# A change to a kernel

A Trainium2 kernel in raw Bass. Each change is traced through the code before it is run; then its result is given, and at the end why.

## The inputs

From the reference program:

~~~python
D_MODEL = 1024
BATCH = 1
SEQ = 512
DEPTH = 2
N_MEM = 256
GROUP_WIDTH = 512
D_MIX = 4 * GROUP_WIDTH
NORM_EPS = 1e-6
RET_HEADS = 4
RET_HEAD_DIM = 128
RET_CHUNK = 128
ROPE_BASE = 10000.0
SSD_HEADS = 8
SSD_HEAD_DIM = 64
SSD_GROUPS = 2
SSD_STATE = 128
SSD_CONV = 4
SSD_CHUNK = 128
SSD_BC = SSD_GROUPS * SSD_STATE
SSD_CONV_DIM = GROUP_WIDTH + 2 * SSD_BC
SSD_NORM_GROUP = GROUP_WIDTH // SSD_GROUPS
DT_MIN = 1e-3
DT_MAX = 1e-1
A_INIT_MIN = 1.0
A_INIT_MAX = 16.0
SB_HEADS = 4
SB_HEAD_DIM = 128
SB_BLOCK = 128
MEM_HEADS = 4
MEM_HEAD_DIM = 128
IN_SIZES = (GROUP_WIDTH, GROUP_WIDTH, GROUP_WIDTH, GROUP_WIDTH,
            SSD_CONV_DIM, GROUP_WIDTH, SSD_HEADS,
            GROUP_WIDTH, GROUP_WIDTH, GROUP_WIDTH, GROUP_WIDTH,
            GROUP_WIDTH, GROUP_WIDTH)
D_IN = sum(IN_SIZES)
D_FF = 2816
D_POOL = 256
POOL_WINDOWS = (2, 4, 8, 16)
POOL_GROUP = D_POOL // len(POOL_WINDOWS)
D_CONV = 256
CONV_WIDTH = 3
NA_HEADS = 8
NA_HEAD_DIM = 64
GRID_W = 64
def setup_inputs(seed=0):
    out = dict(first_inputs(seed))
    for name, value in second_inputs(seed + 1).items():
        if name != "x":
            out[name + "_2"] = value
    return out
def setup_inputs(seed=0):
    import zlib
    import numpy as np
    out = dict(_drawn_inputs(seed))
    spreads = {}
    factors = {'d_skip': 4.763,
     'ssd_norm_g': 3.315,
     'mem_norm_g': 8.0,
     'pool_scale_2': 2.943,
     'rpb_2': 8.0}
    for name, (base, spread) in spreads.items():
        noise = np.random.default_rng([zlib.crc32(name.encode()), seed]).standard_normal(out[name].shape)
        drawn = base * np.exp(spread * noise) if base else spread * noise
        out[name] = jnp.asarray(drawn.astype(out[name].dtype))
    for name, factor in factors.items():
        out[name] = (out[name] * factor).astype(out[name].dtype)
    return out
~~~

## The kernel

This version passes the check below. Parts that the changes do not touch are left out, as marked.

~~~python
from contextlib import ExitStack
from itertools import chain
import numpy as np
import concourse.bass as bass
from concourse import mybir
F32 = mybir.dt.float32
F32R = mybir.dt.float32r
ALU = mybir.AluOpType
ACT = mybir.ActivationFunctionType
AX = mybir.AxisListType
P = 128
DEPTH = 2
SEQ = 512
D = 1024
TILES = SEQ // P
# ... lines 16 to 22 left out
EPS = 1e-6
# ... lines 24 to 29 left out
KB = 4
BC = 512
# ... lines 32 to 38 left out
SUMMED = 2
# ... lines 40 to 42 left out
PRODUCTS = 7
# ... lines 44 to 118 left out
def build(nc, x_in, mem_in, stream, const0, const1, const2, rows1, conv1, w_dt, ln_rows, pool_w, cols2, rpb, sel_in, out):
# ... lines 120 to 124 left out
    with ctx:
        def sb(name, shape, dt=F32, on=ctx):
            return on.enter_context(nc.sbuf_tensor(name, shape, dt))
# ... lines 128 to 136 left out
        raw = sb("raw", [P, 2, KB, BC])
        w_hi = sb("w_hi", [P, 2, KB, BC], F32R)
        w_lo = sb("w_lo", [P, 2, KB, BC], F32R)
        with ExitStack() as over:
            sb("below_rs", [P, BELOW_RS], on=over)
            rs_v = sb("rs_v", [P, 16], on=over)
# ... lines 143 to 150 left out
        tB = sb("tB", [P, 4, 512], on=one)
        mix = sb("mix", [P, 4, 512], on=one)
# ... lines 153 to 229 left out
        I = ident[:, 0:P]
        G = ctx.enter_context(nc.psum_tensor("G", [P, 4, 512], F32))
        A = ctx.enter_context(nc.psum_tensor("A", [P, 4, 512], F32))
# ... lines 233 to 236 left out
        hi_done = sem("hi_done")
        lo_done = sem("lo_done")
        blk_used = sem("blk_used")
        g_done = [sem(f"g_done{i}") for i in range(3)]
        g_free = [sem(f"g_free{i}") for i in range(4)]
# ... lines 242 to 262 left out
        S = stage
# ... lines 264 to 271 left out
        def _(sp):
# ... lines 273 to 280 left out
            class Q:
                ring, split, free = 0, 0, [1, 2]
# ... lines 283 to 285 left out
            def slot_free():
                sp.wait_ge(lo_done, Q.free[Q.ring % 2])
# ... lines 288 to 290 left out
            def ring(b):
                slot_free()
                load(raw[:, Q.ring % 2], b, raw_in[Q.ring % 2])
                taken(Q.split)
                Q.split += 1
            def pieces(b, a0, a1):
                slot_free()
                sp.dma_start(raw[:, Q.ring % 2, :, :].rearrange("p (o k) n -> p o (k n)", o=2),
                             stream[b:b + 2].rearrange("o p n -> p o n")[:, :, a0:a1]).then_inc(raw_in[Q.ring % 2], 16)
# ... lines 300 to 354 left out
        def _(pe):
            mm = nc.tensor.matmul
            pe.sem_inc(blk_used, 2)
            class Pos:
                pair, off, ubase, u = 0, 0, 0, 0
                turn = 0
                held = {}
            def gemm_steps(kbs, jobs, operand_ready=None, fine=False):
                c = 0
                for b, nk in enumerate(kbs):
                    s = (Pos.off + Pos.turn) % 2
                    pe.wait_ge(lo_done, 2 * Pos.pair + Pos.off + 3)
                    if operand_ready:
                        operand_ready(c + nk)
                    for n, (bank, emits) in enumerate(jobs):
                        if b == 0:
                            pe.wait_ge(g_free[bank], Pos.ubase + Pos.u + 1)
# ... lines 372 to 392 left out
            def results_read():
                for bank in range(4):
                    pe.wait_ge(g_free[bank], Pos.ubase + Pos.u + 1)
# ... lines 396 to 454 left out
            def gemm_token_halves(jobs, ready, turn_second):
# ... lines 456 to 460 left out
                for p in range(2):
                    for b in range(2):
                        s = (Pos.off + Pos.turn + b) % 2
                        if p == 0:
                            pe.wait_ge(lo_done, 2 * Pos.pair + Pos.off + b + 3)
                        ready(p, b)
                        for n, (bank, emits) in enumerate(jobs[p]):
                            if bank not in met:
                                pe.wait_ge(g_free[bank], Pos.ubase + Pos.u + 1)
# ... lines 470 to 508 left out
            def gemm_last_half(kbs, order, hi, lo, between, third=False, ready=lambda emit: emit):
# ... lines 510 to 515 left out
                for i, (b, t, k0, k1) in enumerate(order):
                    s = (Pos.off + Pos.turn + b) % 2
                    wh, wl = (w3_hi, w3_lo) if third and b == len(kbs) - 1 else (w_hi[:, s], w_lo[:, s])
                    if first[b] == i:
                        pe.wait_ge(lo_done, 2 * Pos.pair + Pos.off + b + 3)
                    if b == 0:
                        pe.wait_ge(g_free[t], Pos.ubase + Pos.u + 1)
# ... lines 523 to 731 left out
            def last_out():
# ... lines 733 to 739 left out
                pe.wait_ge(S["tr_lo"], base + TILES)
# ... lines 741 to 744 left out
            for l in range(DEPTH):
                Pos.l = l
                more = l + 1 < DEPTH
# ... lines 748 to 803 left out
            def products(units):
                for k in range(PRODUCTS):
                    s, a = (Pos.off + Pos.turn) % 2, BANKS[k]
                    pe.wait_ge(lo_done, 2 * Pos.pair + Pos.off + 3)
                    for i in range(2):
                        if k < 2:
                            pe.wait_ge(g_free[a + i], Pos.ubase + Pos.u + 1)
# ... lines 811 to 813 left out
                        for u in range(units):
# ... lines 815 to 818 left out
                            mm(o, hi, w_hi[:, s, u, :], start=new, stop=False, skip_group_check=True)
                            mm(o, hi, w_lo[:, s, u, :], start=False, stop=False, skip_group_check=True)
                            last = mm(o, lo, w_hi[:, s, u, :], start=False, stop=end, skip_group_check=True)
# ... lines 822 to 834 left out
            def pool_mixer():
                results_read()
# ... lines 837 to 852 left out
            def neighbourhood():
# ... lines 854 to 865 left out
                def turn(i):
# ... lines 867 to 886 left out
                for q in range(len(combos) // 2 + 1):
# ... lines 888 to 890 left out
                    if q:
                        turn(2 * q - 2)
                    advance(c_h, C_H_STEPS[q][0])
                    if q:
                        turn(2 * q - 1)
# ... lines 896 to 899 left out
            for l in range(DEPTH):
                Pos.l = l
                Pos.pair, Pos.off = l * (SPLITS2 // 2) + DEPTH * BLOCK1 // 2, 0
                Pos.ubase, Pos.u = l * UNITS2 + DEPTH * UNITS1, 0
# ... lines 904 to 934 left out
        def _(act):
            fn = nc.scalar.activation
            for i in range(4):
                act.sem_inc(g_free[i], 1)
            act.dma_start(ident[:, :], const0).then_inc(const_in, 16)
            class Pos:
                pair, off, end, ubase, u = 0, 0, 0, 0, 0
                turn = 0
# ... lines 943 to 945 left out
            def landed_raw():
                ring = 2 * Pos.pair + Pos.off - Pos.fewer
                act.wait_ge(raw_in[ring % 2], (ring // 2 + 1) * 16)
                return ring % 2
            def link(ins):
                N.ch += 1
                ins.then_inc(S["act_chain"], 1)
                act.wait_ge(S["act_chain"], N.ch)
            def split(nk=KB, ahead=0):
                r, s = landed_raw(), (Pos.off + Pos.turn) % 2
                act.wait_ge(blk_used, 2 * Pos.pair + Pos.off + 1 - ahead)
                fn(w_hi[:, s, 0:nk, :], raw[:, r, 0:nk, :], ACT.Copy).then_inc(hi_done, 1)
                Pos.off += 1
            def split_half(i, ahead):
                r, s = (2 * Pos.pair + Pos.off - Pos.fewer) % 2, (Pos.off + Pos.turn) % 2
                if i == 0:
                    landed_raw()
                    act.wait_ge(blk_used, 2 * Pos.pair + Pos.off + 1 - ahead)
                ins = fn(w_hi[:, s, 2 * i:2 * i + 2, :], raw[:, r, 2 * i:2 * i + 2, :], ACT.Copy)
                if i == 0:
                    ins.then_inc(S["half_hi"], 1)
                else:
                    ins.then_inc(hi_done, 1)
                    Pos.off += 1
            def split_third():
                r = landed_raw()
                fn(w3_hi[:, :, :], raw[:, r, 0:2, :], ACT.Copy).then_inc(hi_done, 1)
                Pos.off += 1
                Pos.turn = 1 - Pos.turn
# ... lines 975 to 982 left out
            def done(bank):
                if bank < 3:
                    act.wait_ge(g_done[bank], Pos.ubase + Pos.u + 1)
                else:
                    act.wait_ge(blk_used, 2 * Pos.pair + Pos.end + 2)
            def evac4(dst, func=ACT.Copy, src=None, scale=1.0):
                def go():
                    for b in range(4):
                        done(b)
                        fn(dst(b), src(b) if src else G[:, b, :], func, scale=scale).then_inc(g_free[b], 1)
# ... lines 993 to 995 left out
            def gate_out(blocks):
                evac4(lambda b: tB[:, b, :], ACT.Silu)()
                next_unit(blocks)
            def tr_hi(dst, tiles, groups, first=0):
                for t in range(first, first + tiles):
# ... lines 1001 to 1005 left out
            def rsqrt(n, at=0, preload=True):
                N.rs += 1
                if preload:
                    act.preload_act_table_set(LN_EXP)
                act.wait_ge(S["rs_in"], N.rs)
                link(fn(rs_t[:, at:at + n], rs_v[:, at:at + n], ACT.Ln))
                fn(rs_r[:, at:at + n], rs_t[:, at:at + n], ACT.Exp, scale=-0.5).then_inc(S["rs_out"], 1)
            def normed(L, t):
                rsqrt(1, t, preload=False)
# ... lines 1015 to 1030 left out
            def layer_norm(L, bias_rows=None):
                inner, ahead = L < 3 * DEPTH - 1, L % 3 != 1
                if not inner:
                    for t in range(TILES):
                        rsqrt(1, t, preload=False)
                    Pos.u += 1
                    return
                if ahead:
                    split(ahead=1)
# ... lines 1040 to 1043 left out
                if not ahead:
                    split()
                if ahead:
                    split_half(0, 1)
                normed_operand(L, 0, (0, 1))
                if ahead:
# ... lines 1050 to 1057 stand in the diff
                normed_operand(L, 1)
                Pos.end += 2
            def mem_attention():
                for q in range(TILES):
                    if q == 1:
                        split()
# ... lines 1064 to 1078 left out
                tr_hi(mixT_hi, TILES, 1)
            def stick():
                act.preload_act_table_set(LN_EXP)
                flat = A[:, :, :].rearrange("p b n -> p (b n)")
                parts = (slice(512, 1280), slice(0, 512))
# ... lines 1084 to 1102 left out
                tr_hi(mixT_hi, TILES, 1)
            def silu_conv(buf, base):
# ... lines 1105 to 1110 left out
                def silu(b):
                    act.wait_ge(g_free[b], Pos.ubase + Pos.u + 2)
# ... lines 1113 to 1123 left out
            def ssd():
# ... lines 1125 to 1138 left out
                fn(small[:, 8, :], small[:, 9, :], ACT.Exp).then_inc(S["dt_ex"], 1)
                split()
                next_unit(2)
                for c in range(TILES):
                    if c == 1:
                        split()
# ... lines 1145 to 1157 stand in the diff
            act.wait_ge(landed["mem0_in"], 16)
            act.dma_start(x[:, :, :], x_in.rearrange("a (t p) d -> p (a t) d", p=P)).then_inc(x_loaded, 16)
            act.dma_start(cst[:, :], const1).then_inc(const1_in, 16)
            T, K2 = (4, 4), (4, 4)
            for l in range(DEPTH):
                Pos.l = l
                more = l + 1 < DEPTH
                keys = evac4(lambda b: mk[:, b, :], src=lambda b: G[:, b, 256:512])
                values = evac4(lambda b: tA[:, b // 2, (b % 2) * 256:(b % 2) * 256 + 256], src=lambda b: G[:, b, 0:256])
                if l == 0:
                    Pos.pair, Pos.off, Pos.end, Pos.ubase, Pos.u = 0, 0, 2, 0, 0
                    for t in range(2):
                        fn(xn[:, t, :], mem_t[:, t, :], ACT.Square, accum_out=rs_v[:, 8 + t:9 + t]).then_inc(S["m_square"], 1)
                    rsqrt(2, 8, preload=False)
# ... lines 1172 to 1176 left out
                    for t in range(TILES):
                        if t:
                            act.wait_ge(S["x_square"], t)
                        fn(junk, x[:, t, :], ACT.Square, accum_out=rs_v[:, t:t + 1]).then_inc(S["x_square"], 1)
                    rsqrt(4, preload=False)
# ... lines 1182 to 1190 left out
                else:
                    Pos.pair, Pos.off, Pos.end, Pos.ubase, Pos.u = l * (BLOCK1 // 2), 6, 6, l * UNITS1, 2
                unit(evac4(lambda b: fA[:, b, :]), K2)
                mem_attention()
                def queries_and_swaps():
                    evac4(lambda b: fA[:, b, :])()
                    for b in range(4):
                        act.wait_ge(g_free[b], Pos.ubase + Pos.u + 2)
                    for heads, place, name in ((fA, tB[:, :, :], "swap_q"), (fB, xn[:, :, :], "swap_k")):
# ... lines 1200 to 1211 left out
                rsqrt(16)
                split()
                tr_hi(mixT_hi, TILES, 1)
# ... lines 1215 to 1227 left out
                if more:
                    param(act, l, "mem_in")
                    for t in range(2):
                        fn(xn[:, t, :], mem_s[:, t, :], ACT.Square, accum_out=rs_v[:, 8 + t:9 + t]).then_inc(S["mem_sq"], 1)
                    rsqrt(2, 8, preload=False)
                    tr_hi(xT_hi, 2, 2, 2)
                    rsqrt(8, preload=False)
                    split()
                    keys()
                    next_unit(1)
                    tr_hi(mixT_hi, 2, 1)
# ... lines 1239 to 1245 stand in the diff
                next_unit(1)
                def square_y(t):
                    if t:
                        act.wait_ge(S["y_sq"], so_far(l, "y_sq") + t)
                    if t == 3 and more:
                        act.wait_ge(S["x_sq"], so_far(l, "x_sq") + 2)
                    act.wait_ge(g_free[t], Pos.ubase + Pos.u + 2)
                    fn(junk, y_acc[:, t, :], ACT.Square, accum_out=rs_v[:, 10 + t:11 + t]).then_inc(S["y_sq"], 1)
                def square_x(t):
# ... lines 1255 to 1258 left out
                    fn(junk, x[:, t, :], ACT.Square, accum_out=rs_v[:, t:t + 1]).then_inc(S["x_sq"], 1)
# ... lines 1260 to 1262 left out
                rsqrt(2, 10, preload=False)
                square_y(2)
                if more:
# ... lines 1266 to 1268 left out
                    rsqrt(2, 0, preload=False)
                    square_y(3)
                    rsqrt(2, 12, preload=False)
# ... lines 1272 to 1279 left out
                    rsqrt(2, 2, preload=False)
                    tr_hi(xT_hi, 2, 2, 2)
                else:
                    tr_hi(xT_hi, 2, 2)
                    square_y(3)
                    rsqrt(2, 12, preload=False)
# ... lines 1286 to 1288 left out
                assert Pos.off == BLOCK1 + (6 if more else 2) and Pos.u == UNITS1 + 2 * more
            def split_summed(source):
                s = (Pos.off + Pos.turn) % 2
                act.wait_ge(blk_used, 2 * Pos.pair + Pos.off + 1)
                fn(w_hi[:, s, :, :], source, ACT.Copy).then_inc(hi_done, 1)
                Pos.off += 1
            def ffn(L, bias_rows=None):
                for n, units in enumerate(FF_PARTS):
                    for u in range(units):
# ... lines 1298 to 1302 left out
                        for i in range(2):
                            done(i)
                            act.wait_ge(g_free[2 + i], Pos.ubase + Pos.u + 1)
                            fn(work[:, i * 512:i * 512 + 512], G[:, i, :], ACT.Silu).then_inc(g_free[i], 1)
                        if n < SUMMED:
                            act.wait_ge(g_free[2], Pos.ubase + Pos.u + 2)
# ... lines 1309 to 1316 left out
                            act.wait_ge(g_free[3], Pos.ubase + Pos.u + 2)
# ... lines 1318 to 1320 left out
                        else:
                            for i in range(2):
                                act.wait_ge(g_free[2 + i], Pos.ubase + Pos.u + 2)
# ... lines 1324 to 1333 left out
                    if n < SUMMED:
# ... lines 1335 to 1340 left out
                        split_summed(raw[:, 1])
                        act.wait_ge(t3_sum, 32 * (N.parts + 1))
                        split_summed(raw[:, 0])
# ... lines 1344 to 1361 left out
            for l in range(DEPTH):
# ... lines 1363 to 1365 left out
                Pos.ubase, Pos.u = l * UNITS2 + DEPTH * UNITS1, 0
# ... lines 1367 to 1372 left out
                def ub():
                    for b in range(2):
                        done(b)
                        param(act, Pos.l, "shift_in", 16, 16)
                        fn(work[:, b * 512:b * 512 + 512], G[:, b, :], ACT.Copy).then_inc(g_free[b], 1)
                    for b in range(2):
                        done(2 + b)
                        fn(gate_b[:, b * 512:b * 512 + 512], G[:, 2 + b, :], ACT.Copy).then_inc(g_free[2 + b], 1)
# ... lines 1381 to 1415 left out
                def half_hi(i, part):
                    c = slice(32 * part, 32 * part + 32)
# ... lines 1418 to 1420 left out
                def split_part(k):
                    r, s = (2 * Pos.pair + Pos.off - Pos.fewer) % 2, (Pos.off + Pos.turn) % 2
# ... lines 1423 to 1425 left out
                    ins = fn(w_hi[:, s, k, :], raw[:, r, k, :], ACT.Copy)
                    if k < KB - 1:
                        ins.then_inc(S["na_w"], 1)
                    else:
                        ins.then_inc(hi_done, 1)
                        Pos.off += 1
                for i in range(len(combos) + 4):
# ... lines 1433 to 1440 left out
                    if i in (26, 28):
                        b = (i - 26) // 2
                        done(b)
                        fn(z_in(b), G[:, b, :], ACT.Copy).then_inc(g_free[b], 1)
# ... lines 1445 to 1457 left out
        def _(dve):
            tt, ts, stt = nc.vector.tensor_tensor, nc.vector.tensor_scalar, nc.vector.scalar_tensor_tensor
            dve.sem_inc(lo_done, 2)
            class Pos:
                pair, off, end, ubase, u = 0, 0, 0, 0, 0
                turn = 0
# ... lines 1464 to 1466 left out
            def ring():
                return (2 * Pos.pair + Pos.off - Pos.fewer) % 2
            def link(ins):
                N.ch += 1
                ins.then_inc(S["dve_chain"], 1)
                dve.wait_ge(S["dve_chain"], N.ch)
            def split(nk=KB):
                r, s = ring(), (Pos.off + Pos.turn) % 2
                dve.wait_ge(hi_done, 2 * Pos.pair + Pos.off + 1)
# ... lines 1476 to 1481 stand in the diff
                    N.halves += 1
                    dve.wait_ge(S["half_hi"], N.halves)
                else:
                    dve.wait_ge(hi_done, 2 * Pos.pair + Pos.off + 1)
                k = slice(2 * i, 2 * i + 2)
                ins = tt(w_lo[:, s, k, :], raw[:, r, k, :], w_hi[:, s, k, :].bitcast(F32), ALU.subtract)
                if i == 1:
                    ins.then_inc(lo_done, 1)
                    Pos.off += 1
            def split_third():
                dve.wait_ge(hi_done, 2 * Pos.pair + Pos.off + 1)
                tt(w3_lo[:, :, :], raw[:, ring(), 0:2, :], w3_hi[:, :, :].bitcast(F32),
                   ALU.subtract).then_inc(lo_done, 1)
                Pos.off += 1
                Pos.turn = 1 - Pos.turn
# ... lines 1497 to 1504 left out
            def done(bank):
                if bank < 3:
                    dve.wait_ge(g_done[bank], Pos.ubase + Pos.u + 1)
# ... lines 1508 to 1511 left out
            def results_read():
                for bank in range(4):
                    dve.wait_ge(g_free[bank], Pos.ubase + Pos.u + 1)
            def tr_lo(dst_hi, dst_lo, tiles, groups, first=0):
                for t in range(first, first + tiles):
                    for g in range(groups):
                        dve.wait_ge(S["tr_hi"], N.tr + 1)
                        tt(dst_lo[:, 4 * g:4 * g + 4, t * P:t * P + P], A[:, N.tr % 4, :].rearrange("p (c t) -> p c t", c=4),
                           dst_hi[:, 4 * g:4 * g + 4, t * P:t * P + P].bitcast(F32), ALU.subtract).then_inc(S["tr_lo"], 1)
                        N.tr += 1
            def rsqrt(n, scale, eps, at=0):
                ts(rs_v[:, at:at + n], rs_v[:, at:at + n], scale, eps, ALU.mult, ALU.add).then_inc(S["rs_in"], 1)
                newton(n, at)
            def newton(n, at=0):
                v, r, t = rs_v[:, at:at + n], rs_r[:, at:at + n], rs_t[:, at:at + n]
                N.rs += 1
                dve.wait_ge(S["rs_out"], N.rs)
                link(tt(t, r, r, ALU.mult))
                link(tt(t, t, v, ALU.mult))
                link(ts(t, t, -0.5, 1.5, ALU.mult, ALU.add))
                link(tt(r, r, t, ALU.mult))
# ... lines 1533 to 1536 left out
            def mem_attention():
                for q in range(TILES):
# ... lines 1539 to 1545 left out
                    ts(small[:, 0, 0:4], small[:, 2, 0:4], -SCALE, None, ALU.mult).then_inc(S["m_nb"], 1)
# ... lines 1547 to 1551 left out
                    m = mix[:, q, :].rearrange("p (h n) -> p h n", h=4)
                    tt(m, A[:, 0, :].rearrange("p (h n) -> p h n", h=4), heads(small[:, 3, 0:4]),
                       ALU.mult).then_inc(S["m_y"], 1)
                dve.wait_ge(S["m_y"], so_far(l, "m_y") + TILES)
                next_unit(2)
                mixed()
            def gated(t):
                dve.wait_ge(g_free[t], Pos.ubase + Pos.u + 1)
                tt(mix[:, t, :], mix[:, t, :], tB[:, t, :], ALU.mult).then_inc(S["tr_src"], 1)
            def low(t):
                dve.wait_ge(S["tr_hi"], N.tr + 1)
                tt(mixT_lo[:, :, t * P:t * P + P], A[:, N.tr % 4, :].rearrange("p (c t) -> p c t", c=4),
                   mixT_hi[:, :, t * P:t * P + P].bitcast(F32), ALU.subtract).then_inc(S["tr_lo"], 1)
                N.tr += 1
            def mixed(prepare=None, split_at=TILES - 1):
                for t in range(TILES):
# ... lines 1568 to 1572 left out
                for t in range(TILES):
                    low(t)
            def add_out(half, first=False, banks=range(4)):
                for b in banks:
# ... lines 1577 to 1582 left out
                    ins.then_inc(g_free[b], 1)
            def mean_square(name, count, n, at):
                dve.wait_ge(S[name], so_far(l, name) + count)
                ts(rs_v[:, at:at + n], rs_v[:, at:at + n], 1.0 / D, EPS, ALU.mult, ALU.add).then_inc(S["rs_in"], 1)
            def added(t):
                done(t)
                o = y_acc[:, t, 512:1024]
                tt(o, o, G[:, t, :], ALU.add).then_inc(g_free[t], 1)
            def weighed(t):
                dve.wait_ge(g_free[t], Pos.ubase + Pos.u + 2)
# ... lines 1593 to 1603 left out
                nc.vector.sem_inc(S["tr_src"], 2)
            def last_out(finish, gated_squares):
                if more:
                    for t in range(TILES):
                        finish(t)
                    split()
                    next_unit(1)
                    low(0)
                    low(1)
                    split()
# ... lines 1614 to 1624 stand in the diff
                    low(3)
                add_out(0)
                next_unit(1)
                split()
                added(0)
                added(1)
# ... lines 1631 to 1634 left out
                newton(2, 10)
                x_sum(0)
                x_sum(1)
                if more:
# ... lines 1639 to 1646 left out
                    newton(2, 0)
# ... lines 1648 to 1652 left out
                    newton(2, 12)
# ... lines 1654 to 1657 left out
                    newton(2, 2)
# ... lines 1659 to 1662 left out
                else:
# ... lines 1664 to 1670 left out
                    newton(2, 12)
# ... lines 1672 to 1676 left out
            def retention():
                dve.wait_ge(const1_in, 16)
                for i in range(8):
# ... lines 1680 to 1682 left out
                    swapped = tB[:, i, :] if i < 4 else xn[:, (i - 4) // 2, i % 2 * 512:i % 2 * 512 + 512]
# ... lines 1684 to 1702 left out
                for c in range(TILES):
# ... lines 1704 to 1710 left out
                    nc.vector.tensor_copy(mix[:, c, :], A[:, 1, :]).then_inc(S["r_yu"], 1)
# ... lines 1712 to 1721 left out
                    for h in range(HEADS):
                        ins = nc.vector.bn_stats(stats[:, 4 * c + h, :], mix[:, c, h * P:h * P + P])
# ... lines 1724 to 1727 left out
                ts(rs_v[:, 0:16], mean_var[:, :, 1], EPS, None, ALU.add).then_inc(S["rs_in"], 1)
                newton(16)
                def prepare(t):
                    m = mix[:, t, :].rearrange("p (h n) -> p h n", h=4)
                    link(tt(m, m, heads(mean_var[:, 4 * t:4 * t + 4, 0]), ALU.subtract))
# ... lines 1733 to 1735 left out
            def stick():
                flat = A[:, :, :].rearrange("p b n -> p (b n)")
                parts = (slice(512, 1280), slice(0, 512))
                for h in range(HEADS):
                    if h == 3:
                        split()
                    for n, c in enumerate(parts):
# ... lines 1743 to 1750 left out
                        tt(flat_lo[:, c], sB[:, c], hi.bitcast(F32), ALU.subtract).then_inc(S["s_sp"], 1)
# ... lines 1752 to 1754 left out
                    nc.vector.tensor_copy(mix[:, :, h * P:h * P + P],
# ... lines 1756 to 1762 left out
            def conv_in(buf, base):
                split()
                param(dve, Pos.l, "conv_in")
                for b in range(4):
# ... lines 1767 to 1773 left out
                    ins.then_inc(g_free[b], 1)
# ... lines 1775 to 1778 left out
            def ssd():
# ... lines 1780 to 1800 left out
                link(ts(small[:, 5, :], A[:, 2, 32:64], -1.0, None, ALU.mult))
                tt(small[:, 9, :], small[:, 5, :], small[:, 4, :], ALU.subtract).then_inc(S["dt_sub"], 1)
                add_out(1, banks=(0, 1))
                for c in range(TILES):
# ... lines 1805 to 1812 left out
                                          A[:, 2, 0:256]).then_inc(S["x_tc"], 1)
                dve.wait_ge(S["x_tc"], so_far(l, "x_tc") + 8)
                def weighted(c):
                    f2 = fA[:, c, :].rearrange("p (h n) -> p h n", n=64)
                    link(tt(f2, tA[:, c, :].rearrange("p (h n) -> p h n", n=64), per_head(dl[:, 8 * c:8 * c + 8]), ALU.mult))
# ... lines 1818 to 1826 stand in the diff
                                                            scalar=0.0, op0=ALU.mult, op1=ALU.add,
                                                            accum_out=rs_v[:, 2 * c + g:2 * c + g + 1]))
                def finish(c):
                    for g in range(2):
                        o = mix[:, c, g * 256:g * 256 + 256]
                        ins = stt(out=o, in0=o, scalar=rs_r[:, 2 * c + g:2 * c + g + 1],
                                  in1=row[:, SSD_G + g * 256:SSD_G + g * 256 + 256], op0=ALU.mult, op1=ALU.mult)
                    ins.then_inc(S["tr_src"], 1)
                dve.wait_ge(S["dt_ex"], so_far(l, "dt_ex") + 3)
                weighted(0)
                for c in range(TILES):
                    if c == 1:
# ... lines 1839 to 1861 stand in the diff
                    for g in range(2):
                        ins = tt(sB[:, 1024 + g * 512:1536 + g * 512].rearrange("p (h n) -> p h n", n=P),
                                 sB[:, g * 512:g * 512 + 512].rearrange("p (h n) -> p h n", n=P),
# ... lines 1865 to 1870 stand in the diff
                        dve.wait_ge(S["d_sc"], so_far(l, "d_sc") + c + 1)
                        tt(part.rearrange("p (h n) -> p h n", n=64), A[:, 0, :].rearrange("p (h n) -> p h n", n=64),
                           per_head(small[:, 6, 8 * c:8 * c + 8]), ALU.mult).then_inc(S["d_in"], 1)
# ... lines 1874 to 1881 stand in the diff
                        s3 = state[:, :].rearrange("p (h n) -> p h n", n=64)
                        link(tt(s3, s3, per_head(small[:, 7, 8 * c:8 * c + 8]), ALU.mult))
                        tt(state[:, :], state[:, :], A[:, 1, :], ALU.add).then_inc(S["d_st"], 1)
                    if c:
                        dve.wait_ge(S["d_in"], so_far(l, "d_in") + c + 1)
                        link(tt(m, m, part, ALU.add))
                    if c < 3:
# ... lines 1889 to 1910 stand in the diff
            for l in range(DEPTH):
                Pos.l = l
                more = l + 1 < DEPTH
                if l == 0:
                    Pos.pair, Pos.off, Pos.end, Pos.ubase, Pos.u = 0, 0, 2, 0, 0
                    dve.wait_ge(S["m_square"], 2)
                    ts(rs_v[:, 8:10], rs_v[:, 8:10], 1.0 / D, EPS, ALU.mult, ALU.add).then_inc(S["rs_in"], 1)
                    newton(2, 8)
# ... lines 1919 to 1928 left out
                    ts(rs_v[:, 0:4], rs_v[:, 0:4], 1.0 / D, EPS, ALU.mult, ALU.add).then_inc(S["rs_in"], 1)
                    newton(4)
                    dve.wait_ge(x_loaded, 16)
                    param(dve, l, "pre_g_in")
                    for t in range(TILES):
# ... lines 1934 to 1943 left out
                else:
                    Pos.pair, Pos.off, Pos.end, Pos.ubase, Pos.u = l * (BLOCK1 // 2), 6, 6, l * UNITS1, 2
# ... lines 1946 to 1964 left out
                tt(wdt_lo[:, :, :], wdt[:, :, :], wdt_hi[:, :, :].bitcast(F32), ALU.subtract).then_inc(S["wdt_l"], 1)
# ... lines 1966 to 1968 left out
                assert Pos.off == BLOCK1 + (6 if more else 2) and Pos.u == UNITS1 + 2 * more
            def add_half(scale, half, keep=False, tiles=range(4)):
                def go():
                    for b in tiles:
# ... lines 1973 to 1978 left out
                        ins.then_inc(g_free[b], 1)
                        if keep:
                            dve.wait_ge(g_free[b], Pos.ubase + Pos.u + 2)
                            nc.vector.bn_stats(stats[:, 2 * b + half, :], o)
                return go
            def second_half(t, scale):
                done(t)
                o = x[:, t, 512:1024]
                if scale == 1.0:
                    ins = tt(o, o, G[:, t, :], ALU.add)
                else:
                    ins = stt(out=o, in0=o, scalar=scale, in1=G[:, t, :], op0=ALU.mult, op1=ALU.add)
                ins.then_inc(g_free[t], 1)
# ... lines 1992 to 1999 stand in the diff
                ts(rs_v[:, 2:4], mean_var[:, 2:4, 1], eps, None, ALU.add).then_inc(S["rs_in"], 1)
            def last_scaled():
                newton(2, 2)
                stt(out=nmx[:, 0, 2:4], in0=mean_var[:, 2:4, 0], scalar=-1.0, in1=rs_r[:, 2:4],
                    op0=ALU.mult, op1=ALU.mult).then_inc(S["ln_bias"], 2)
            def measured(t, scale, eps):
                second_half(t, scale)
                second_stats(t)
                link(nc.vector.bn_aggr(mean_var[:, t, :], stats[:, 2 * t:2 * t + 2, :].rearrange("p a b -> p (a b)")))
                ts(rs_v[:, t:t + 1], mean_var[:, t, 1:2], eps, None, ALU.add).then_inc(S["rs_in"], 1)
            def scaled(t):
                newton(1, t)
                stt(out=nmx[:, 0, t:t + 1], in0=mean_var[:, t, 0:1], scalar=-1.0, in1=rs_r[:, t:t + 1],
                    op0=ALU.mult, op1=ALU.mult).then_inc(S["ln_bias"], 1)
            def low_parts(L, pair, banks):
                for bank in banks:
                    dve.wait_ge(S["v_hi"], 8 * L + 4 * pair + bank + 1)
                    part = slice(2 * bank, 2 * bank + 2), slice(256 * pair, 256 * pair + 256)
                    tt(xT_lo[:, part[0], part[1]], xT_f[:, part[0], part[1]],
                       xT_hi[:, part[0], part[1]].bitcast(F32), ALU.subtract).then_inc(S["v_lo"], 1)
# ... lines 2020 to 2025 left out
            def result(t, parts):
                link(stt(out=x[:, t, :], in0=x[:, t, :], scalar=mean_var[:, t, 0:1], in1=lnr[:, 0, :],
                         op0=ALU.subtract, op1=ALU.mult))
                newton(1, t)
# ... lines 2030 to 2032 left out
            def layer_norm(L, scale, eps):
                inner, ahead = L < 3 * DEPTH - 1, L % 3 != 1
                if not inner:
                    param(dve, L // 3, "ln_in", L % 3 + 1, 3)
                    for t in range(TILES):
                        measured(t, scale, eps)
                        result(t, (slice(0, 512), slice(512, 1024)) if t == 3 else (slice(0, 1024),))
                    Pos.u += 1
                    return
                for t in (0, 1):
                    measured(t, scale, eps)
                    scaled(t)
                    if ahead and t == 0:
                        split()
                if ahead:
                    split_half(0)
                else:
                    split()
                low_parts(L, 0, (0,))
                if ahead:
                    second_half(2, scale)
# ... lines 2054 to 2069 stand in the diff
                s = (Pos.off + Pos.turn) % 2
                dve.wait_ge(hi_done, 2 * Pos.pair + Pos.off + 1)
                tt(w_lo[:, s, :, :], source, w_hi[:, s, :, :].bitcast(F32), ALU.subtract).then_inc(lo_done, 1)
                Pos.off += 1
            def low_h(u, a, b, source):
                N.ff += 1
                dve.wait_ge(S["ff_hi"], N.ff)
                tt(hs[:, u, 1, a:b, :], source.rearrange("p (a t) -> p a t", a=b - a), hs[:, u, 0, a:b, :].bitcast(F32),
                   ALU.subtract).then_inc(S["ff_lo"], 1)
            def sums_of_h(u):
                dve.wait_ge(g_free[2], Pos.ubase + Pos.u + 2)
                dve.wait_ge(g_free[3], Pos.ubase + Pos.u + 2)
                h11, h21, h12, h22 = (work[:, 1024 + i * 256:1280 + i * 256] for i in range(4))
                s1, s2, s3, s4 = (work[:, i * 256:i * 256 + 256] for i in range(4))
                tt(s3, h11, h21, ALU.subtract)
                link(tt(s1, h22, h21, ALU.subtract))
                link(stt(out=s2, in0=s1, scalar=-1.0, in1=h11, op0=ALU.mult, op1=ALU.subtract))
                stt(out=s4, in0=s2, scalar=-1.0, in1=h12, op0=ALU.mult, op1=ALU.subtract).then_inc(S["ff_sum"], 1)
            def first_weight_sum():
# ... lines 2089 to 2092 left out
                tt(raw[:, 1], raw[:, 1], raw[:, 0], ALU.add).then_inc(S["w_sum"], 1)
            def second_weight_sum():
                dve.wait_ge(raw2_in[1], 32 * (N.parts + 1))
                dve.wait_ge(S["w_sum"], 2 * N.parts + 1)
                tt(raw2[:, 0], raw[:, 1], raw2[:, 1], ALU.add).then_inc(S["w_sum"], 1)
            def read_product(k, n, tiles=(0, 1), blocks_ahead=0):
                half, col = QUARTER[k]
                op = ALU.add if SIGN[k] > 0 else ALU.subtract
                for i in tiles:
# ... lines 2102 to 2114 left out
            def ffn(L, before=None):
                for n, units in enumerate(FF_PARTS):
                    for u in range(units):
# ... lines 2118 to 2123 left out
                        for i in range(2):
                            done(2 + i)
                            dve.wait_ge(g_free[i], Pos.ubase + Pos.u + 2)
                            ins = tt(work[:, 1024 + i * 512:1536 + i * 512], work[:, i * 512:i * 512 + 512],
                                     G[:, 2 + i, :], ALU.mult)
                            ins.then_inc(g_free[2 + i], 1)
# ... lines 2130 to 2143 left out
                        elif n < SUMMED:
                            low_h(u, 1, 3, work[:, 1536:2048])
                        else:
                            for i in range(2):
                                N.ff += 1
                                dve.wait_ge(S["ff_hi"], N.ff)
                                tt(h_lo[:, 2 * u + i, :], work[:, 1024 + i * 512:1536 + i * 512],
                                   h_hi[:, 2 * u + i, :].bitcast(F32), ALU.subtract).then_inc(S["ff_lo"], 1)
# ... lines 2152 to 2157 left out
                    if n < SUMMED:
                        split_summed(raw2[:, 1])
                        read_product(2, n)
                        split_summed(raw[:, 1])
                        read_product(3, n)
                        split_summed(raw[:, 0])
# ... lines 2164 to 2179 left out
            for l in range(DEPTH):
# ... lines 2181 to 2183 left out
                Pos.ubase, Pos.u = l * UNITS2 + DEPTH * UNITS1, 0
# ... lines 2185 to 2207 left out
                for ch in range(2):
                    dve.wait_ge(S["y2h"], so_far(l, "y2h") + ch + 1)
                    stt(out=y2_lo[:, 4 + ch, :], in0=A[:, 2 + ch, :], scalar=col2[:, ch, 3:4], in1=y2_hi[:, 4 + ch, :].bitcast(F32),
                        op0=ALU.mult, op1=ALU.subtract).then_inc(S["y2l"], 1)
# ... lines 2212 to 2228 left out
                def normed(i):
# ... lines 2230 to 2234 left out
                    ts(w, w, nmx[:, 3, i:i + 1], None, ALU.mult).then_inc(S["n_pn"], 1)
                def half_lo(i, part):
                    c = slice(32 * part, 32 * part + 32)
                    dve.wait_ge(S["n_oo"], so_far(l, "n_oo") + 2 * i + part + 1)
                    tt(y2_lo[:, i, :].rearrange("p (r c) -> p c r", c=GRID_W)[:, c],
                       qp[:, i, :].rearrange("p (c r) -> p c r", r=NA_R)[:, c],
                       y2_hi[:, i, :].bitcast(F32).rearrange("p (r c) -> p c r", c=GRID_W)[:, c],
                       ALU.subtract).then_inc(S["n_ol"], 1)
                def split_part(k):
                    r, s = ring(), (Pos.off + Pos.turn) % 2
                    if k < KB - 1:
                        dve.wait_ge(S["na_w"], so_far(l, "na_w") + k + 1)
                    else:
                        dve.wait_ge(hi_done, 2 * Pos.pair + Pos.off + 1)
                    ins = tt(w_lo[:, s, k, :], raw[:, r, k, :], w_hi[:, s, k, :].bitcast(F32), ALU.subtract)
                    if k == KB - 1:
                        ins.then_inc(lo_done, 1)
# ... lines 2252 to 2262 left out
                for b in range(2):
                    done(2 + b)
                    dve.wait_ge(g_free[b], Pos.ubase + Pos.u + 2)
                    tt(z[b], z[b], G[:, 2 + b, :], ALU.mult).then_inc(g_free[2 + b], 1)
                Pos.u, Pos.end = Pos.u + 1, Pos.end + 2
                split()
                results_read()
                for b in range(2):
                    o = conv_out[:, b * 512:b * 512 + 512]
                    gb = gate_b[:, b * 512:b * 512 + 512]
                    link(ts(o, z[b], col2[:, b, 1:2], None, ALU.mult))
# ... lines 2274 to 2276 left out
                for ch in range(2):
                    dve.wait_ge(S["y2h"], so_far(l, "y2h") + ch + 3)
                    tt(y2_lo[:, 6 + ch, :], gate_b[:, ch * 512:ch * 512 + 512], y2_hi[:, 6 + ch, :].bitcast(F32),
                       ALU.subtract).then_inc(S["y2l"], 1)
# ... lines 2281 to 2286 left out
        def _(pool):
# ... lines 2288 to 2301 left out
            def sums_of_weights(l, f, part):
# ... lines 2303 to 2305 left out
                ring = split - l * (SPLITS2 - RING2) - (PRODUCTS - 4) * (SUMMED * f + part)
                pool.wait_ge(half_in[0], 32 * p + 32)
                pool.wait_ge(raw_in[0], (ring // 2 + 2) * 16)
                add_from(raw[:, 0], b + 2, 1, t3_sum)
                pool.wait_ge(lo_done, split + 5)
# ... lines 2311 to 2314 left out
            for l in range(DEPTH):
# ... lines 2316 to 2335 left out
                for c in range(TILES):
                    pool.wait_ge(S["x_tc"], so_far(l, "x_tc") + 2 * c + 1)
                    nc.gpsimd.tensor_tensor(mix[:, c, :].rearrange("p (h n) -> p h n", n=64),
# ... lines 2339 to 2348 left out
            for l in range(DEPTH):
# ... lines 2350 to 2361 left out
                pool.wait_ge(lo_done, DEPTH * BLOCK1 + l * SPLITS2 + 2 * sum(FF_PARTS[0:SUMMED]) + SUMMED * PRODUCTS + 2)
# ... lines 2363 to 2380 left out
    def add(w, col, rows=None):
# ... lines 2382 to 2451 left out
~~~

## The check

Each version is built for the chip and then run in the instruction-level simulator with its race detector on. The run must end, and the outputs must be finite and agree with the reference within bounds. A version can fail by a data race, a semaphore race, a deadlock, NaN or inf, wrong values, a read of memory that it has not written, or a refusal by the build. The simulator fills memory that was never written with NaN and refuses most reads of bytes that still belong to an earlier tile.

## Change 1, to the kernel above

~~~diff
--- before.py
+++ after.py
@@ -1050,8 +1050,11 @@
                     split_half(1, 1)
                 else:
                     split()
+                if not ahead:
+                    rsqrt(2, 2, preload=False)
                 normed_operand(L, 0, (2, 3))
-                rsqrt(2, 2, preload=False)
+                if ahead:
+                    rsqrt(2, 2, preload=False)
                 scale_normed(L, 2)
                 scale_normed(L, 3)
                 Pos.u += 1
@@ -1145,13 +1148,17 @@
                     if c == 3:
                         gate_out(2 if Pos.l + 1 < DEPTH else 1)
                         act.preload_act_table_set(LN_EXP)
-                        split()
-                        if l + 1 == DEPTH:
+                        if l + 1 < DEPTH:
+                            split()
+                        else:
                             for k in range(6):
+                                if k == 4:
+                                    split()
                                 v = slice(k % 2 * 256, k % 2 * 256 + 256)
                                 act.wait_ge(S["d_gm"], k // 2 + 1)
                                 fn(tA[:, k // 2, v], mix[:, k // 2, v], ACT.Square,
                                    accum_out=rs_v[:, k:k + 1]).then_inc(S["d_gs"], 1)
+                            rsqrt(6, preload=False)
                     act.wait_ge(S["d_t"], so_far(l, "d_t") + c + 1)
                     fn(sB[:, 0:1024], sB[:, 0:1024], ACT.Exp).then_inc(S["d_e"], 1)
             act.preload_act_table_set(LN_EXP)
@@ -1239,7 +1246,6 @@
                     split()
                     tr_hi(mixT_hi, 2, 1, 2)
                 else:
-                    rsqrt(6, preload=False)
                     tr_hi(mixT_hi, 2, 1)
                     rsqrt(2, 6, preload=False)
                     tr_hi(mixT_hi, 2, 1, 2)
@@ -1476,6 +1482,14 @@
                 tt(w_lo[:, s, 0:nk, :], raw[:, r, 0:nk, :], w_hi[:, s, 0:nk, :].bitcast(F32),
                    ALU.subtract).then_inc(lo_done, 1)
                 Pos.off += 1
+            def low_half(i):
+                r, s = ring(), (Pos.off + Pos.turn) % 2
+                dve.wait_ge(hi_done, 2 * Pos.pair + Pos.off + 1)
+                k = slice(2 * i, 2 * i + 2)
+                ins = tt(w_lo[:, s, k, :], raw[:, r, k, :], w_hi[:, s, k, :].bitcast(F32), ALU.subtract)
+                if i == 1:
+                    ins.then_inc(lo_done, 1)
+                    Pos.off += 1
             def split_half(i):
                 r, s = ring(), (Pos.off + Pos.turn) % 2
                 if i == 0:
@@ -1614,11 +1628,9 @@
                     low(2)
                     low(3)
                 else:
-                    low(0)
+                    low(1)
                     gated_squares(3)
                     ts(rs_v[:, 6:8], rs_v[:, 6:8], 1.0 / 256, EPS, ALU.mult, ALU.add).then_inc(S["rs_in"], 1)
-                    low(1)
-                    finish(2)
                     newton(2, 6)
                     finish(3)
                     low(2)
@@ -1818,9 +1830,18 @@
                     if c < 3:
                         link(tt(sA[:, c * 512:c * 512 + 512].rearrange("p (h n) -> p h n", n=64), f2,
                                 per_head(small[:, 8, 8 * c:8 * c + 8]), ALU.mult))
+                def gated_early(c):
+                    dve.wait_ge(g_free[c], Pos.ubase + Pos.u + (1 if c == 2 else 2))
+                    m = mix[:, c, :]
+                    ins = tt(m, m, tB[:, c, :], ALU.mult)
+                    if more:
+                        link(ins)
+                    else:
+                        ins.then_inc(S["d_gm"], 1)
                 def gated_squares(c):
                     m = mix[:, c, :]
-                    link(tt(m, m, tB[:, c, :], ALU.mult))
+                    if c == 3:
+                        link(tt(m, m, tB[:, c, :], ALU.mult))
                     for g in range(2):
                         v = m[:, g * 256:g * 256 + 256]
                         link(nc.vector.tensor_tensor_reduce(out=tA[:, c, g * 256:g * 256 + 256], in0=v, in1=v, scale=1.0,
@@ -1839,23 +1860,21 @@
                         split()
                     if c == 3:
                         next_unit(2 if more else 1)
-                        if not more:
-                            results_read()
-                            for k in range(3):
-                                tt(mix[:, k, :], mix[:, k, :], tB[:, k, :], ALU.mult).then_inc(S["d_gm"], 1)
+                        results_read()
+                        gated_early(2)
                     t = sB[:, 0:1024].rearrange("p (h n) -> p h n", n=P)
                     dve.wait_ge(S["d_bc"], so_far(l, "d_bc") + c + 1)
                     tt(t, A[:, 0:2, :].rearrange("p b (h n) -> p (b h) n", n=P),
                        heads(small[:, 4, 8 * c:8 * c + 8], 8), ALU.subtract).then_inc(S["d_sub"], 1)
+                    if c == 3 and not more:
+                        dve.wait_ge(S["d_gs"], 6)
+                        ts(rs_v[:, 0:6], rs_v[:, 0:6], 1.0 / 256, EPS, ALU.mult, ALU.add).then_inc(S["rs_in"], 1)
                     dve.wait_ge(S["d_sub"], so_far(l, "d_sub") + c + 1)
                     tt(t, t, c1v("upto_neg").unsqueeze(1).to_broadcast([P, 8, P]), ALU.min).then_inc(S["d_t"], 1)
-                    if c == 3:
-                        split()
-                        if more:
-                            results_read()
-                        else:
-                            dve.wait_ge(S["d_gs"], 6)
-                            ts(rs_v[:, 0:6], rs_v[:, 0:6], 1.0 / 256, EPS, ALU.mult, ALU.add).then_inc(S["rs_in"], 1)
+                    if c == 3 and more:
+                        low_half(0)
+                    elif c == 3:
+                        newton(6)
                     dve.wait_ge(S["d_e"], so_far(l, "d_e") + c + 1)
                     if c:
                         dve.wait_ge(S["d_y"], so_far(l, "d_y") + c)
@@ -1865,6 +1884,9 @@
                                  A[:, 2, g * P:g * P + P].unsqueeze(1).to_broadcast([P, 4, P]), ALU.mult)
                     ins.then_inc(S["d_sc"], 1)
                     m, part = mix[:, c, :], sB[:, 0:512]
+                    if c == 2:
+                        gated_early(0)
+                        gated_early(1)
                     dve.wait_ge(S["d_kv"], so_far(l, "d_kv") + c + 1)
                     dve.wait_ge(S["d_skip"], so_far(l, "d_skip") + c + 1)
                     if c:
@@ -1874,8 +1896,8 @@
                     else:
                         nc.vector.sem_inc(S["d_in"], 1)
                     if c == 3 and not more:
-                        newton(6)
                         finish(0)
+                        finish(1)
                     if c == 0:
                         nc.vector.tensor_copy(state[:, :], A[:, 1, :]).then_inc(S["d_st"], 1)
                     elif c < 3:
@@ -1889,22 +1911,23 @@
                         weighted(c + 1)
                     elif more:
                         mean_square("mem_sq", 2, 2, 8)
-                        gated_squares(0)
                         param(dve, l + 1, "mem_g_in")
                         newton(2, 8)
                         for k in range(2):
                             stt(out=xn[:, k, :], in0=mem_s[:, k, :], scalar=rs_r[:, 8 + k:9 + k], in1=row[:, MEM_G:MEM_G + D],
                                 op0=ALU.mult, op1=ALU.mult).then_inc(S["tr_src"], 1)
                     else:
-                        finish(1)
+                        split()
+                        low(0)
+                        finish(2)
                     dve.wait_ge(S["d_y"], so_far(l, "d_y") + c + 1)
                     link(tt(m, m, A[:, 3, :], ALU.add))
                     nc.vector.sem_inc(S["d_yu"], 1)
                 if more:
-                    gated_squares(1)
+                    low_half(1)
                     tr_lo(xT_hi, xT_lo, 2, 2, 2)
-                    gated_squares(2)
-                    gated_squares(3)
+                    for c in range(TILES):
+                        gated_squares(c)
                     rsqrt(8, 1.0 / 256, EPS)
                 return finish, gated_squares
             K2 = (4, 4)
@@ -1992,8 +2015,8 @@
             def second_stats(t):
                 dve.wait_ge(g_free[t], Pos.ubase + Pos.u + 2)
                 link(nc.vector.bn_stats(stats[:, 2 * t + 1, :], x[:, t, 512:1024]))
-            def last_measured(eps):
-                for t in (2, 3):
+            def last_measured(eps, tiles=(2, 3)):
+                for t in tiles:
                     second_stats(t)
                 for t in (2, 3):
                     link(nc.vector.bn_aggr(mean_var[:, t, :], stats[:, 2 * t:2 * t + 2, :].rearrange("p a b -> p (a b)")))
@@ -2054,16 +2077,19 @@
                 low_parts(L, 0, (1,))
                 if not ahead:
                     second_half(2, scale)
+                    second_stats(2)
                 second_half(3, scale)
                 if ahead:
                     split_half(1)
                     last_measured(eps)
                     low_parts(L, 0, (2, 3))
                 else:
-                    split()
-                    low_parts(L, 0, (2, 3))
-                    last_measured(eps)
+                    last_measured(eps, (3,))
+                    split()
+                    low_parts(L, 0, (2,))
                 last_scaled()
+                if not ahead:
+                    low_parts(L, 0, (3,))
                 low_parts(L, 1, range(4))
                 Pos.u, Pos.end = Pos.u + 1, Pos.end + 2
             def split_summed(source):
~~~

### Trace

**Step 1. Hunks in order.**
- Act `layer_norm`: `rsqrt(2, 2)` goes ahead of `normed_operand(L, 0, (2, 3))` where `ahead` is false.
- Act `ssd`, c == 3: in the last layer `split()` moves inside the six-square loop at k == 4, and `rsqrt(6)` follows the loop. It goes from the later else branch.
- DVE `low_half(i)`: new, writes half of `w_lo[:, s]`; the second half increments `lo_done`.
- DVE `last_out`, else: loses `low(0)` and `finish(2)`; `low(1)` comes first.
- `gated_early(c)`: new product `mix * tB`, waiting on `g_free[c]`. `gated_squares` multiplies only for c == 3.
- DVE `ssd`: `results_read` at c == 3 for both layers; `gated_early(0)` and `(1)` at c == 2; the `d_gs` wait comes before `d_t`; `newton(6)` before `d_e`; `finish(0..2)`, `split()` and `low(0)` inside the loop; `low_half(0)` and `(1)` where `more`.
- DVE `last_measured(eps, tiles)` and the order for `not ahead`.

**Step 2. Layer norm with L % 3 == 1.** Does DVE wait for something that Act now issues later? Act runs its splits, then `rsqrt(2, 2)`, which waits on `rs_in`, then `normed_operand(L, 0, (2, 3))`. DVE runs `second_half(2)`, `second_stats(2)`, `second_half(3)`, then `last_measured(eps, (3,))`, which ends with the `rs_in` increment, then `split()`. That increment precedes every wait on the new Act position. `split()` waits on `hi_done` from an Act split that comes before `rsqrt`. `low_parts(L, 0, (2,))` waits on `v_hi` from the operand after it. `last_scaled` waits on `rs_out`, already issued. Act's `scale_normed` calls come after the operand and no DVE wait before `ln_bias` needs them. Statistics of tile 2 are linked before `bn_aggr`, which still loops over both tiles. No cycle appears.

**Step 3. `g_free` values in `gated_early`.** Each bank starts at 1 and gains one per unit, so with u the gate's unit the read of `tB` is allowed at ubase + u + 2. At c == 2 DVE has not yet called `next_unit`, and the wait for tiles 0 and 1 is `u + 2`. At c == 3 u is one larger and tile 2 waits for `u + 1`: the same number. The increment is attached to the Act Silu that writes `tB`, so the data is there.

**Step 4. Is `mix[:, c]` complete at these reads?** Tile 0 ends with `link(tt(m, m, A[:, 3, :], ALU.add))` in iteration 0, tile 1 in iteration 1, tile 2 in iteration 2. `link` waits for completion on a semaphore, which the Trainium skill's VectorE page names among the things that remove a stale read after a write on that engine. Tile 3 is multiplied in `gated_squares(3)` after its own iteration. Each tile is thus multiplied exactly once, in both layers.

**Step 5. Can the c == 2 wait block for ever?** DVE waits for Silu of banks 0 and 1. Act reaches `gate_out` after its c == 2 `Exp`, which needs `d_t`(2), already issued by DVE. `gate_out` needs the gate GEMM from the PE; its weight blocks were split by Act and DVE no later than c == 1. Nothing printed asks DVE for more. Whether the PE issues the end of that GEMM before its work that waits on `d_in`(2) or `d_st`(2) stands in lines 523 to 731, which are left out.

**Step 6. Last layer, c == 3, by hand.** `d_gm` reaches 2 in iteration 2 and 3 after `gated_early(2)`. Act squares k = 0, 1 at `d_gm` 1, k = 2, 3 at 2, then splits, then k = 4, 5 at 3. `d_gs` reaches 6. Its split needs a landed block and `blk_used` of an earlier block, not the current DVE split. DVE issues `d_sub`, waits for `d_gs` 6, issues `rs_in`, then `d_t`, then `newton(6)` waits for `rs_out`. Act's `rsqrt(6)` waits only on `rs_in`, then goes to `d_t`. Both sides agree; the order of `N.rs`, 6 then `(2, 6)`, is the same on both engines.

**Step 7. Memory around the squares.** Act writes `tA[:, 0..2]`. Are readers left? `weighted(2)` read `tA[:, 2]` in iteration 1 under `link`, and Pool's reads are covered by `d_skip`, which DVE waited on in iterations 0 to 2 before these products. `d_gm` 3 follows all of that; for tile 0, `d_gm` 1 follows `weighted(0)` and `d_skip`(0). `finish(0)` overwrites `mix[:, 0]` after `d_gs` 6, so Act has read it. `finish` reads `rs_r`, whose last Newton product is linked.

**Step 8. `tr_src` and `low`.** `finish` runs in order 0, 1, 2, 3, so a count still means a prefix of tiles. `low(0)` runs first, then `low(1)`, `(2)`, `(3)`: `N.tr` increases in tile order. `low(0)` waits on `tr_hi`, which Act issues after the c == 3 `Exp` on `d_t`, and which needs a PE transpose of tile 0. DVE has by then given `tr_src` 2, and `d_sc`, `d_in` for c == 3.

**Step 9. Can that transpose wait on `d_yu`(4)?** DVE now reaches `low(0)` before reading `A[:, 3, :]` and before the last `nc.vector.sem_inc(S["d_yu"], 1)`. The visible transpose counts come in fours, so tiles 0 and 1 appear to take banks 0 and 1. Bank 0's last DVE read is the one before `d_in`, and bank 1's scores are read before `d_sub`. So no bank conflict with `A[:, 3]` is needed. If the PE nevertheless waits for `d_yu` first, this is a deadlock; the PE's wait is left out.

**Step 10. Late `lo_done`.** With `more`, `low_half(0)` writes 0:2 and `low_half(1)` writes 2:4 of one slot; no call between changes `Pos.off` or `Pos.turn`, so `s` and `r` agree, and `hi_done` is met. The increment comes once, after `d_y`(3) and after `param(dve, l + 1, "mem_g_in")`. A PE GEMM step waiting on it before the y product, or an SP ring load waiting on it whose block is needed first, would close a cycle; the order of both stands in left-out lines. In the last layer the split precedes `d_y`(3) and needs only Act's finished split.

**Step 11. Squares with `more`.** `gated_squares(0..3)` follow `tr_lo`, each multiply-reduce linked, writing `rs_v` 0 to 7 while Newton worked on 8 to 9. `rsqrt(8)` follows on both engines in the same order. In the last layer `gated_squares(3)` fills 6 and 7 before the `ts`.

**Step 12. Weighing.** Every visible count, slot and data order closes. The likely faults are deadlocks through unseen PE or SP waits: `low(0)` ahead of `d_yu`, the delayed `lo_done`, and the c == 2 gate wait. None is shown by a printed line. The riskiest access is Act's overwriting of `tA[:, 0..2]` and reading of `mix`, closed by `act.wait_ge(S["d_gm"], k // 2 + 1)`. The forecast is a pass, with deadlock as the main alternative.

Verdict before the run: it passes the check (chance of passing: 66 in 100).

### Result

The version passed the check.

## Why change 1 passed

A near version failed with a data race:

~~~text
PsumBankConflict: PSUM bank conflict (core 0): PE WRITE(A) and the earlier DVE READ(A) both use PSUM bank 4, partitions 0-31, and nothing orders them: the earlier instruction is DVE instruction #768 and engine PE is only synchronized with DVE instructions through #765.
Prior Instruction I-20499 : DVE TensorTensor wait:S[d_sc]>=8 out=[dt.float32@sB_set:[[2048, 128], [1, 512]]] in=[dt.float32@A_set:[[2048, 128], [1, 512]], dt.float32@small_set+216:[[384, 128], [1, 8], [0, 64]]] op=AluOpType.mult  update:S[d_in]++1
[cut]
~~~

From that version to this one:

~~~diff
--- before.py
+++ after.py
@@ -1888,7 +1888,4 @@
                         gated_early(0)
                         gated_early(1)
-                    if c == 3 and not more:
-                        finish(0)
-                        finish(1)
                     dve.wait_ge(S["d_kv"], so_far(l, "d_kv") + c + 1)
                     dve.wait_ge(S["d_skip"], so_far(l, "d_skip") + c + 1)
@@ -1899,4 +1896,7 @@
                     else:
                         nc.vector.sem_inc(S["d_in"], 1)
+                    if c == 3 and not more:
+                        finish(0)
+                        finish(1)
                     if c == 0:
                         nc.vector.tensor_copy(state[:, :], A[:, 1, :]).then_inc(S["d_st"], 1)
~~~

The tightest place is the last layer's c == 3 trip. `finish(0)` ends with `ins.then_inc(S["tr_src"], 1)`, the signal on which the PE likely begins transposing tile 0 into A's first bank (the PE wait is left out). In the same trip DVE still reads that bank in the product that increments `d_in`: `A[:, 0, :].rearrange("p (h n) -> p h n", n=64)`.

Here `finish(0)` and `finish(1)` stand after that product. DVE is strict FIFO and an engine-attached increment fires on completion, as the Trainium skill's PSUM page says, so `tr_src` carries the earlier read with it.

The near version put both calls before the product. Its message names the pair: a PE write of A in bank 4 against DVE #768, the product waiting on `S[d_sc]>=8` and incrementing `d_in`, with PE synchronized only through #765. G holds four banks, so bank 4 fits A's first. Each `finish` is two instructions; #765 is the end of `finish(0)` if the waits before the product take no numbers, and the end of `finish(1)` if two of them do.

The rule is that two engines' accesses to one bank and quadrant must be ordered; it comes from the message, and the PSUM page agrees. The passing kernel had the same guard: `newton(6)` and `finish(0)` followed the product there. `finish(2)` likewise comes after the last read of `A[:, 2]` printed in DVE's `ssd`.

On a chip. No chip run of this version is shown, and a pass in the simulator leaves that open.

The trace in hindsight. Steps 8 and 9 decided it in part: step 8 noted that `tr_src` 2 comes with `d_in` for c == 3 already given, and step 9 that bank 0's last DVE read is the one before `d_in`. Neither said that the place of `finish(0)` after that product is what orders the PE's write; step 12 named the `tA` overwrite as the riskiest access instead.

Steps 5, 9 and 10 rested on left-out PE and SP lines, and step 9's bank for tile 0 was a guess that the near message supports. The pass settles, for the simulator, that the feared `d_yu` and late `lo_done` cycles do not occur. The trace's possible deadlocks are absent from this version there.

To carry over. When a call that signals another engine moves among reads of a PSUM bank which that engine will overwrite, check that the signal covers the last such read (attached to that read or to an engine instruction after it on its own queue, or issued behind a wait or an explicit drain that covers the read), or that the other engine also waits on a later signal that covers the read, since the wait covers only instructions up to the signal.
